# A change to a kernel

A Trainium2 kernel in raw Bass. Each change is traced through the code before it is run; then its result is given, and at the end why.

## The inputs

From the reference program:

~~~python
D_MODEL = 1024
BATCH = 1
SEQ = 512
DEPTH = 2
MIX_WIDTH = D_MODEL
A_HEADS = 4
A_HEAD_DIM = MIX_WIDTH // 2 // A_HEADS
A_WIDTH = A_HEADS * A_HEAD_DIM
B_HEADS = 4
B_HEAD_DIM = MIX_WIDTH // 2 // B_HEADS
B_WIDTH = B_HEADS * B_HEAD_DIM
IN_AB = A_WIDTH + 2 * B_WIDTH
CONV_WIDTH = 31
POOL_WINDOWS = (2, 4, 8, 16)
C_GROUPS = len(POOL_WINDOWS)
C_GROUP_DIM = D_MODEL // C_GROUPS
D_FF = int(math.ceil((8 * D_MODEL / 3) / 256) * 256)
N_EVEN = (DEPTH + 1) // 2
N_ODD = DEPTH // 2
RMS_EPS = 1e-6
LN_EPS = 1e-5
GRID_W = 64
CTX_LEN = 256
N_MIXERS = 2
BLOCK = 128
WINDOW = 128
HEAD_DIM = 64
A_HEADS_2 = D_MODEL // HEAD_DIM
A_KV_HEADS = max(1, A_HEADS_2 // 8)
B_HEADS_2 = D_MODEL // (2 * HEAD_DIM)
D_FF_2 = 4 * D_MODEL
N_MOD = 6
ROPE_BASE = 10000.0
SUBLN_EPS = 1e-5
NEG_INF = -1e30
DEEPNORM_ALPHA = (2 * DEPTH) ** 0.25
DEEPNORM_BETA = (8 * DEPTH) ** -0.25
N_A_LAYERS = (DEPTH + 1) // 2
N_B_LAYERS = DEPTH // 2
_drawn_inputs = setup_inputs
def setup_inputs(seed=0):
    out = dict(first_inputs(seed))
    for name, value in second_inputs(seed + 1).items():
        if name != "x":
            out[name + "_2"] = value
    return out
def setup_inputs(seed=0):
    import zlib
    import numpy as np
    out = dict(_drawn_inputs(seed))
    spreads = {}
    factors = {'conv_b': 3.7,
     'conv_ln_b': 7.282,
     'ctx_2': 3.409,
     'b_ada_2': 3.13,
     'a_wq_2': 5.403,
     'a_wk_2': 5.316,
     'a_sink_2': 8.0,
     'b_lq1_2': 64.0,
     'b_lk1_2': 64.0,
     'b_lq2_2': 8.0,
     'b_lk2_2': 64.0,
     'b_subln_g_2': 8.0}
    for name, (base, spread) in spreads.items():
        noise = np.random.default_rng([zlib.crc32(name.encode()), seed]).standard_normal(out[name].shape)
        drawn = base * np.exp(spread * noise) if base else spread * noise
        out[name] = __import__('jax').numpy.asarray(drawn.astype(out[name].dtype))
    for name, factor in factors.items():
        out[name] = (out[name] * factor).astype(out[name].dtype)
    return out
~~~

## The kernel

This version passes the check below. Parts that the changes do not touch are left out, as marked.

~~~python
import math
from contextlib import ExitStack
import numpy as np
import concourse.bass as bass
import concourse.mybir as mybir
F32 = mybir.dt.float32
F32R = mybir.dt.float32r
BF16 = mybir.dt.bfloat16
ALU = mybir.AluOpType
ACT = mybir.ActivationFunctionType
AX_X = mybir.AxisListType.X
P = 128
D = 1024
KT = D // P
T = 512
C = 256
TT = T + C
# ... lines 18 to 21 left out
NTT = TT // P
# ... lines 23 to 28 left out
HPAD = T + 2 * PADP
# ... lines 30 to 46 left out
UNITS = [(e, n, h) for e in range(2) for n in Q_TILES for h in range(4)]
# ... lines 48 to 52 left out
X_ONLY = [(0, T)]
# ... lines 54 to 80 left out
def build(nc, ins, out):
    ctx = ExitStack()
    with ctx:
# ... lines 84 to 86 left out
        def share(signal, phases):
            before = 0
            for phase, n in phases.items():
                shared[f"{phase}_{signal}"] = (signal, before)
                before += n
        with_ctx = ["l1", "l2"]
        norms = ["n1", "n2", "n3", "n4", "n5", "l1", "l2", "l3", "l4"]
# ... lines 94 to 101 stand in the diff
        share("m", {"n5": 2 * KT, "l1": 2 * KT, "l2": 2 * KT, "l3": KT})
        share("mu", {n: 1 for n in norms[5:]})
        share("d", {"l1": 2 * KT, "l2": 2 * KT, "l3": KT, "l4": KT})
        share("res", {"n5": KT, "l1": KT, "l2": KT, "l3": KT, "l4": KT})
        for kind, steps in (("ff", FF_IT), ("ml", ML_IT)):
            pair = (kind + "0", kind + "1")
            for signal in ("silu" if kind == "ff" else "relu", "mul", "hi", "h"):
                for n, phase in enumerate(pair):
                    shared[f"{phase}_{signal}"] = (f"{kind}_{signal}", 2 * steps * n)
            for n, phase in enumerate(pair):
# ... lines 112 to 119 left out
        def sem(name):
            name = shared.get(name, (name, 0))[0]
            if name not in sems:
                sems[name] = ctx.enter_context(nc.semaphore(name))
            return sems[name]
        def when(name, count):
            return sem(name), count + shared.get(name, (name, 0))[1]
        def block_used(b):
            return when("w_used", 2 * b + 2)
        X = sb("X", [P, KT, TT])
# ... lines 130 to 135 left out
        tmp = sb("tmp", [P, 4, TT])
        std = sb("std", [P, TT])
        std_r = nc.alloc_sbuf_tensor_at("std_r", [P, TT], F32R, offset=nc.sbuf_base - 4 * TT)
        rstd = sb("rstd", [P, TT])
        rstd_r = nc.alloc_sbuf_tensor_at("rstd_r", [P, TT], F32R, offset=nc.sbuf_base - 4 * TT)
        vec = sb("vec", [P, N_VEC])
        ident = sb("ident", [P, P])
        ones = sb("ones", [P, P])
        epsr = sb("epsr", [P, 3])
        modT = sb("modT", [P, 2, N_MOD * KT, 2])
        s1 = sb("s1", [P, 4, KT, 2])
        s2 = sb("s2", [P, 4, KT, 2])
        rg = sb("rg", [P, 4, KT])
        rb = sb("rb", [P, 4, KT])
        csil = sb("csil", [P, KT, 2])
        sel4 = sb("sel4", [4, 2])
# ... lines 152 to 157 stand in the diff
        arena_at = nc.sbuf_base - 4 * ARENA
        def carve(at, *shape):
            n = int(np.prod(shape))
            assert at + n <= ARENA, (at, shape)
            a = arena[:, at:at + n]
# ... lines 163 to 223 left out
        ps = ctx.enter_context(nc.psum_tensor("ps", [P, 8, 512], F32))
        psf = ps[:, :, :].rearrange("p b n -> p (b n)")
        def window(n):
            return (max(0, n - 1), min(QT, n + 2)) if n < QT else (0, 0)
        def keys(n):
            return [*range(*window(n)), *range(QT, NTT)]
# ... lines 230 to 232 left out
        def mod(layer, which, k, src):
            return modT[:, layer, which * KT + k, src:src + 1]
        block = ctx.enter_context(nc.Block())
        @block.sync
        def _(sp):
            def load_small(name, dst):
                sp.dma_start(dst, ins[name]).then_inc(sem("small"), 16)
            def load(b, slot, half):
                sp.dma_start(raw[:, slot, half * HALF:(half + 1) * HALF],
                             ins["stream"][b, :, half * HALF:(half + 1) * HALF]).then_inc(sem(f"raw{slot}{half}"), 16)
            for h in range(2):
                sp.dma_start(X[:, 4 * h:4 * h + 4, 0:T], ins["xT"][:, 4 * h:4 * h + 4, :]).then_inc(sem(f"x{h}"), 16)
            sp.dma_start(vec[:, :], ins["vec"]).then_inc(sem("vec"), 16)
            for b in range(RING):
                for half in range(2):
                    load(b, b, half)
            load_small("sel4", sel4[:, :])
            load_small("csd", csd)
            load_small("fmap", fmap)
            sp.dma_start(dft.rearrange("p a b c -> p (a b c)"), ins["dft"]).then_inc(sem("dft"), 16)
            sp.dma_start(ident[:, :], ins["ident"]).then_inc(sem("tables"), 16)
            sp.dma_start(X[:, :, T:TT], ins["ctxT"]).then_inc(sem("tables"), 16)
            with sp.Fori(1, N_BLOCKS // RING) as i:
                for s in range(RING):
                    for half in range(2):
                        sp.wait_ge(*when("w_used", 2 * RING * i + (2 * (s - RING) + half + 1)))
                        load(RING * i + s, s, half)
            for b in range(N_BLOCKS // RING * RING, N_BLOCKS):
                for half in range(2):
                    sp.wait_ge(*when("w_used", 2 * (b - RING) + half + 1))
                    load(b, b % RING, half)
            for h in range(2):
                sp.wait_ge(*when("l4_res", 4 * h + 4))
                sp.dma_start(out[:, 4 * h:4 * h + 4, :], X[:, 4 * h:4 * h + 4, 0:T]).then_inc(sem("stored"), 16)
            sp.wait_ge(*when("stored", 32))
        @block.gpsimd
        def _(pool):
# ... lines 270 to 294 left out
        def _(pe):
            def product(dst, cols, b, off, rhs, k, kn):
                mm = None
                for w, part in ((whi, 0), (whi, 1), (wlo, 0)):
                    for c, (c0, n) in enumerate(cols):
                        mm = pe.matmul(dst[c], w[:, b % RING, off:off + P], rhs(k, part, c0, n),
                                       start=(k == 0 and w is whi and part == 0), stop=(k == kn - 1 and w is wlo))
                return mm
            def a_rhs(k, part, c0, n):
                return (Ahi, Alo)[part][:, k, c0:c0 + n]
            def h_rhs(slot):
                return lambda k, part, c0, n: (hhi, hlo)[part][:, slot, k, c0:c0 + n]
            def columns(name, blocks, cols, dsts, ready=None):
                for k in range(KT):
                    if ready:
                        pe.wait_ge(*when(ready, k + 1))
                    for n, (b, at) in enumerate(blocks):
                        if k % 4 == 0:
                            pe.wait_ge(*when("w_split", 2 * b + (k // 4 + 1)))
                        for j in range(2):
                            mm = product(dsts[2 * n + j], cols, at, k * 256 + j * P, a_rhs, k, KT)
                            if j == 0 and k == KT - 1:
                                mm.then_inc(sem(name), 1)
                            if j == 1 and k == 3 and n == 0:
# ... lines 319 to 335 stand in the diff
                    for c, (c0, n) in enumerate(cols):
# ... lines 337 to 343 stand in the diff
                slots = 8 // len(cols)
                dst = [[ps[:, (j % slots) * len(cols) + c, 0:n] for c, (_, n) in enumerate(cols)] for j in range(8)]
                blocks = [(b0 + i, b0 + i) for i in range(4)]
                for i in ((0, 2, 3) if ready else range(4)):
                    both = bool(ready) and i == 0
                    if 2 * i + 2 > slots:
                        pe.wait_ge(*when(f"{name}_evac", 2 * i + 2 - slots))
# ... lines 351 to 357 stand in the diff
            columns("win_done", win[2:3], X_ONLY, banks[4:6])
            columns("win_done", win[3:4], X_ONLY, banks[6:8])
            pe.wait_ge(*when("u", 2))
            columns("win_done", win[4:5], X_ONLY, banks[0:2])
            columns("win_done", win[5:6], X_ONLY, banks[2:4])
            pe.wait_ge(*when("small", 16 * N_SMALL))
# ... lines 364 to 367 left out
            for h in range(HEADS_A):
# ... lines 369 to 375 left out
                for t in range(QT):
                    mm = pe.matmul(psf[:, zb + t * 256:zb + (t + 1) * 256], pf[:, h, t * P:(t + 1) * P], csm[:, h, :],
# ... lines 378 to 388 left out
            for h in range(4):
                pe.wait_ge(*when("conv", h + 1))
                pe.matmul(ps[:, 4 + h, :], ones[:, :], conv[:, h, :], start=True, stop=True).then_inc(sem("cmu"), 1)
            for h in range(4):
# ... lines 393 to 395 left out
                pe.matmul(ps[:, h, :], ones[:, :], tmp[:, h, 0:T], start=True, stop=True).then_inc(sem("cvar"), 1)
# ... lines 397 to 503 left out
            def turned(u, t):
# ... lines 505 to 629 left out
            for h in range(8):
                pe.wait_ge(*when("oB_sq", h + 1))
                for t in range(QT):
                    mm = pe.matmul(ps[:, 4, h * QT + t:h * QT + t + 1], tmp[:, h % 4, t * P:(t + 1) * P], ones[:, 0:1],
# ... lines 634 to 636 left out
            for h in range(8):
                if h >= 4:
                    pe.wait_ge(*when("oB_n", h - 3))
                for t in range(QT):
                    mm = pe.matmul(ps[:, 4 + h % 4, t * P:(t + 1) * P],
                                   hnorm[:, 1, h * QT + t:h * QT + t + 1].to_broadcast([P, P]), ident[:, :], start=True, stop=True)
                mm.then_inc(sem("oB_b"), 1)
            dense("woB", B_WOB, X_ONLY, "OB_split")
            layernorm("l3", X_ONLY, "woB_evac", 0)
            mlp(1, "ml1", X_ONLY, "l3_out")
            layernorm("l4", X_ONLY, "ml1_dfree", 8 * ML_IT)
        @block.scalar
        def _(act):
            def copy(dst, src, scale=1.0):
                return act.activation(dst, src, ACT.Copy, scale=scale)
            def norm_squares(name, src, ready, before, each, width):
                for k in range(KT):
                    if ready == "x":
                        act.wait_ge(*when(f"x{k // 4}", 16))
                    else:
                        act.wait_ge(*when(ready, before + each * (k + 1)))
# ... lines 658 to 668 stand in the diff
                    copy(Ahi[:, k, 0:width], src(k)).then_inc(sem(f"{name}_hi"), 1)
            def normed(k):
# ... lines 671 to 677 stand in the diff
                for k in range(KT):
                    act.wait_ge(*when(f"{name}_m", len(cols) * (k + 1)))
                    for c, (c0, n) in enumerate(cols):
                        mm = act.activation(Ahi[:, k, c0:c0 + n], modin[:, k % 2, c0:c0 + n], ACT.Identity, bias=s2[:, use, k, c:c + 1])
                    mm.then_inc(sem(f"{name}_hi"), 1)
# ... lines 683 to 689 stand in the diff
                    act.wait_ge(*when(f"{name}_y", k + 1))
                    bias = v("ln2_b", KT + k) if use is None else rb[:, use, k:k + 1]
                    act.activation(X[:, k, 0:width], X[:, k, 0:width], ACT.Identity, bias=bias).then_inc(sem(f"{name}_res"), 1)
            act.wait_ge(*when("setup", 4))
            rms("n1", 0, "x", 0)
            act.wait_ge(*when("lam", 2))
            act.activation(lamt[:, 2:4], lamt[:, 0:2], ACT.Exp).then_inc(sem("lam"), 1)
            for t, j in enumerate((2, 3, 6, 7)):
# ... lines 698 to 701 left out
                act.activation(tmp[:, t, 0:T], ps[:, j, :], ACT.Sigmoid).then_inc(sem("sig"), 1)
            act.wait_ge(*when("csm_done", 1))
            for c in range(2):
                copy(csm[:, :, c * P:(c + 1) * P], ps[:, 4 + c, :].rearrange("p (h e) -> p h e", h=HEADS_A)).then_inc(sem("csm"), 1)
            for h in range(HEADS_A):
# ... lines 707 to 711 left out
                copy(pf[:, h, :], ps[:, h, :]).then_inc(sem("pf"), 1)
            def fourier_mid(h):
# ... lines 714 to 717 left out
                copy(zz[:, h % 2, :], psf[:, zb:zb + 1024]).then_inc(sem("z"), 1)
            def fourier_out(h):
                act.wait_ge(*when("y_done", h + 1))
                copy(Ahi[:, h, 0:T], ps[:, h, :]).then_inc(sem("mix_hi"), 1)
# ... lines 722 to 731 left out
            copy(c4[:, :, 0:2], csil[:, :, :]).then_inc(sem("c4"), 1)
            for h in range(4):
                act.wait_ge(*when("cd", h + 1))
                act.activation(tmp[:, h, 0:T], conv[:, h, :], ACT.Square).then_inc(sem("csq"), 1)
            for h in range(4):
                act.wait_ge(*when("cvar", h + 1))
                act.activation(pf[:, h, :], ps[:, h, :], ACT.Sqrt, scale=1.0 / P, bias=epsr[:, 1:2]).then_inc(sem("cstd"), 1)
            for h in range(4):
                act.wait_ge(*when("cy", h + 1))
                act.activation(tmp[:, h, 0:T], conv[:, h, :], ACT.Silu, bias=v("conv_ln_b", h)).then_inc(sem("csilu"), 1)
            for h in range(4):
                act.wait_ge(*when("csilu", h + 1))
                copy(Ahi[:, 4 + h, 0:T], tmp[:, h, 0:T]).then_inc(sem("mix_hi"), 1)
            def swiglu(f, name):
                B0 = B_FF[f]
                def rows(b_a, gap):
                    for e in range(2):
                        act.wait_ge(*block_used(b_a + gap * e))
                        copy(arow[:, e, :], ps[0:4, 6 + e, 0:256]).then_inc(sem(f"{name}_arow"), 1)
                def step(i, b, slot, first):
                    rows(b, 1 if first else 2)
                    for j in range(2):
# ... lines 754 to 759 left out
                        act.activation(tmp[:, 2 + j, 0:T], ps[:, j, :], ACT.Silu).then_inc(sem(f"{name}_silu"), 1)
                    for j in range(2):
                        act.wait_ge(*when(f"{name}_mul", 2 * i + j + 1))
                        copy(hhi[:, slot, j, 0:T], tmp[:, j, 0:T]).then_inc(sem(f"{name}_hi"), 1)
# ... lines 764 to 770 left out
            rms("n2", 0, "wout_evac", 0)
            act.dma_start(icnt.rearrange("p a b -> p (a b)"), ins["icnt"]).then_inc(sem("icnt"), 16)
            swiglu(0, "ff0")
            rms("n3", 0, "ff0_dfree", 8 * FF_IT, split=False)
            for k in range(KT):
                act.wait_ge(*when("pool_y", k // 2 + 1))
                copy(Ahi[:, k, 0:T], tmp[:, k % 4, 0:T]).then_inc(sem("pool_hi"), 1)
            rms("n4", 0, "pool_evac", 0)
            for name, dst in (("cosq", cosq), ("sinq", sinq), ("masks", masks.rearrange("p a k -> p (a k)"))):
                act.dma_start(dst, ins[name]).then_inc(sem("tables"), 16)
            swiglu(1, "ff1")
            rms("n5", 0, "ff1_dfree", 8 * FF_IT, split=False)
            split_hi_modulated("n5", 0, X_CTX)
            def swap_halves(swap, slot, src, scale):
                for q in range(4):
                    mm = copy(swap[32 * q:32 * q + 32, slot, :], src[32 * (q ^ 1):32 * (q ^ 1) + 32, :], scale)
                return mm
            act.wait_ge(*when("tables", 16 * 5))
            copy(maskb[:, 0, :], ident[:, :]).then_inc(sem("maskb"), 1)
            copy(maskb[:, 1:3, :], masks).then_inc(sem("maskb"), 1)
            for j in range(2):
                if j:
                    act.wait_ge(*block_used(B_KV))
                else:
                    act.wait_ge(*when("kvA_done", 1))
                bank = 4 + 2 * j
                copy(kd[:, j, T:TT], ps[:, bank + 1, 0:C])
                swap_halves(swapA, j, ps[:, bank, :], 1.0).then_inc(sem("kvA_swap"), 1)
            act.wait_ge(*block_used(B_KV + 1))
            copy(vT[:, 0:T], ps[:, 0, :])
            copy(vT[:, T:TT], ps[:, 1, 0:C]).then_inc(sem("kvA_evac"), 1)
            for j in range(8):
# ... lines 803 to 806 left out
                bank = 2 * (j % 4)
                copy(O[:, j, T:TT], ps[:, bank + 1, 0:C], SCALE)
# ... lines 809 to 812 left out
                swap_halves(swapA, j % 2, ps[:, bank, :], SCALE).then_inc(sem("qA_swap"), 1)
            act.sem_inc(sem("ptA"), 2)
            act.sem_inc(sem("sA_free"), 2)
            with act.Fori(0, 2) as g:
                def take_query(e, h):
                    half = slice(DH * (h % 2), DH * (h % 2) + DH)
                    copy(qs[4 * e + h][half], O[half, bass.ds(4 * g + (2 * e + h // 2), 1), :].rearrange("p a t -> p (a t)")).then_inc(sem("qs_hi"), 1)
                act.wait_ge(*when("qA_evac", 8))
                copy(kh[:, :], kd[:, bass.ds(g, 1), :].rearrange("p a t -> p (a t)")).then_inc(sem("ks_hi"), 1)
                for h in range(4):
                    take_query(0, h)
                def take_turned(u):
# ... lines 825 to 832 left out
                    copy(ptA[u // 4 % 2][:, 0:nk, h * P:(h + 1) * P],
                         psf[:, four:four + nk * P].rearrange("p (t q) -> p t q", t=nk)).then_inc(sem("ptA"), 1)
# ... lines 835 to 849 left out
            for k in range(KT):
                if k == 0:
                    act.wait_ge(*when("oA", 25))
                copy(Ahi[:, k, :], O[:, k, :]).then_inc(sem("OA_hi"), 1)
            layernorm("l1", X_CTX, 2, 1)
            def mlp(l, name, cols):
                B0 = B_ML[l]
                width = sum(n for _, n in cols)
                def step(i, b_u, slot, first):
# ... lines 859 to 868 left out
                    for j in range(2):
                        act.wait_ge(*when(f"{name}_mul", 2 * i + j + 1))
                        copy(hhi[:, slot, j, 0:width], tmp[:, j, 0:width]).then_inc(sem(f"{name}_hi"), 1)
# ... lines 872 to 880 left out
            with act.Fori(0, 4) as st:
                b = 3 * st + B_QKV
                def swapped(src, scale, nth):
                    act.wait_ge(*when("qkB", 4 * st + nth + 1))
                    swap_halves(swapB, nth % 2, src, scale).then_inc(sem("swB"), 1)
# ... lines 886 to 898 left out
                def key_swap(m):
# ... lines 900 to 905 left out
                    copy(rot[:, m, T:TT], ps[:, 7, 0:C]).then_inc(sem("qkB_free1"), 1)
# ... lines 907 to 916 left out
                for t in range(NTT):
# ... lines 918 to 921 left out
                    copy(vB[:, t, :], ps[:, 4 + t % 2, 0:256]).then_inc(sem("vB"), 1)
                for u in range(10):
                    if 1 <= u < 9:
                        act.wait_ge(*when("denB", 16 * st + 2 * u - 1))
                        p0 = probB[(u - 1) % 3]
                        copy(p0, p0, sm[:, (u - 1) % 4, 4:5]).then_inc(sem("p0B"), 1)
                    if u < 8:
                        act.wait_ge(*when("turnB", 8 * st + u + (2 if u < 2 else 1)))
                        for t in range(2):
# ... lines 931 to 933 left out
                            act.activation((probB2[u % 2] if t else probB[u % 3]), psf[:, a:a + TT], ACT.Exp, bias=c[:, t:t + 1],
                                           accum_out=c[:, 2 + t:3 + t]).then_inc(sem("sB_free"), 1)
                    if u >= 2:
# ... lines 937 to 939 left out
                        copy(aT[:, :, n * P:(n + 1) * P],
                             psf[:, 4 * 512:4 * 512 + TT].rearrange("p (t q) -> p t q", t=NTT)).then_inc(sem("aT"), 1)
            for h in range(8):
                act.wait_ge(*when("oB_t", 2 * h + 2))
                act.activation(tmp[:, h % 4, 0:T], tmp[:, h % 4, 0:T], ACT.Square).then_inc(sem("oB_sq"), 1)
            act.wait_ge(*when("oB_flag", 1))
            act.activation(hnorm[:, 1, :], ps[:, 4, 0:8 * QT], ACT.Sqrt, scale=1.0 / P, bias=epsr[:, 2:3]).then_inc(sem("oB_std"), 1)
            for h in range(8):
                act.wait_ge(*when("oB_n", h + 1))
                copy(Ahi[:, h, 0:T], O[:, h, 0:T]).then_inc(sem("OB_hi"), 1)
            layernorm("l3", X_ONLY, 2, 3)
            mlp(1, "ml1", X_ONLY)
            layernorm("l4", X_ONLY, 2, None)
        @block.vector
        def _(dve):
# ... lines 955 to 969 stand in the diff
                    if k >= 1:
                        split_lo(f"{name}_out", f"{name}_hi", k - 1, tmp[:, (k - 1) % 4, 0:T], T)
            def modulated(name, k, use, c, c0, n):
                if k >= 2 and c == 0:
                    dve.wait_ge(*when(f"{name}_out", k - 1))
                dve.scalar_tensor_tensor(out=modin[:, k % 2, c0:c0 + n], in0=X[:, k, c0:c0 + n], scalar=s1[:, use, k, c:c + 1],
                                         in1=rstd[:, c0:c0 + n], op0=ALU.mult, op1=ALU.mult).then_inc(sem(f"{name}_m"), 1)
            def split_lo_modulated(name, k, use, cols):
                dve.wait_ge(*when(f"{name}_hi", k + 1))
                for c, (c0, n) in enumerate(cols):
                    mm = dve.scalar_tensor_tensor(out=Alo[:, k, c0:c0 + n], in0=modin[:, k % 2, c0:c0 + n],
                                                  scalar=s2[:, use, k, c:c + 1], in1=Ahi[:, k, c0:c0 + n],
                                                  op0=ALU.add, op1=ALU.subtract)
                mm.then_inc(sem(f"{name}_out"), 1)
            def layernorm(name, cols, bank, use):
                width = sum(n for _, n in cols)
                dve.wait_ge(*when(f"{name}_mu", 1))
                for k in range(KT):
                    for c, (c0, n) in enumerate(cols):
# ... lines 989 to 995 stand in the diff
                            for c, (c0, n) in enumerate(cols):
                                modulated(name, k, use, c, c0, n)
                        if k >= 1:
                            split_lo_modulated(name, k - 1, use, cols)
                    dve.wait_ge(*when(f"{name}_m", len(cols) * KT))
                for k in range(KT):
                    gain = v("ln2_g", KT + k) if use is None else rg[:, use, k:k + 1]
                    dve.scalar_tensor_tensor(out=X[:, k, 0:width], in0=X[:, k, 0:width], scalar=gain, in1=rstd[:, 0:width],
                                             op0=ALU.mult, op1=ALU.mult).then_inc(sem(f"{name}_y"), 1)
            dve.memset(ones[:, :], 1.0).then_inc(sem("setup"), 1)
            for i, e in enumerate((RMS_EPS, LN_EPS, LN_EPS * SUB_SCALE * SUB_SCALE)):
                dve.memset(epsr[:, i:i + 1], e).then_inc(sem("setup"), 1)
# ... lines 1008 to 1011 left out
            products = rstd[:, T:T + 2 * DH].rearrange("p (i d) -> p i d", i=2)
            dve.tensor_tensor(products, pairs[:, :, 0], pairs[:, :, 1], ALU.mult).then_inc(sem("lam"), 1)
            dve.wait_ge(*when("lam", 1))
            dve.tensor_reduce(lamt[:, 0:2], products, AX_X, ALU.add).then_inc(sem("lam"), 1)
            rms("n1", ("mix_g", 0))
# ... lines 1017 to 1019 left out
            dve.tensor_scalar(lamt[:, 5:6], lamt[:, 4:5], LAM_INIT, -1.0, ALU.add, ALU.mult).then_inc(sem("lam"), 1)
# ... lines 1021 to 1023 left out
            for first in (0, 2):
# ... lines 1025 to 1030 left out
                for t in pair:
                    dve.tensor_scalar(conv[:, t, :], upad[:, t, 0:T], vec[:, w + t * TAPS:w + t * TAPS + 1], v("conv_b", t),
                                      ALU.mult, ALU.add).then_inc(sem("tap"), 1)
                taps = first * (TAPS - 1)
                with dve.Fori(1, TAPS - 1) as tap:
                    for t in pair:
                        dve.wait_ge(*when("tap", 2 * tap + (taps + t - first - 1)))
                        dve.scalar_tensor_tensor(out=conv[:, t, :], in0=upad[:, t, bass.ds(tap, T)],
                                                 scalar=vec[:, bass.ds(tap + (w + t * TAPS), 1)], in1=conv[:, t, :],
                                                 op0=ALU.mult, op1=ALU.add).then_inc(sem("tap"), 1)
                for t in pair:
                    last = w + t * TAPS + TAPS - 1
                    dve.wait_ge(*when("tap", taps + 2 * (TAPS - 1) + t - first - 1))
                    dve.scalar_tensor_tensor(out=conv[:, t, :], in0=upad[:, t, TAPS - 1:TAPS - 1 + T], scalar=vec[:, last:last + 1],
                                             in1=conv[:, t, :], op0=ALU.mult, op1=ALU.add).then_inc(sem("conv"), 1)
# ... lines 1046 to 1049 left out
            for h in range(4):
                dve.wait_ge(*when("cmu", h + 1))
                dve.scalar_tensor_tensor(out=conv[:, h, :], in0=ps[:, 4 + h, :], scalar=-1.0 / P, in1=conv[:, h, :],
                                         op0=ALU.mult, op1=ALU.add).then_inc(sem("cd"), 1)
            for h in range(4):
                dve.wait_ge(*when("cstd", h + 1))
                dve.reciprocal(pf[:, h, :], pf[:, h, :]).then_inc(sem("crstd"), 1)
# ... lines 1057 to 1062 left out
            for j in range(8):
# ... lines 1064 to 1067 left out
                dve.tensor_tensor(X[:, j, 0:T], ps[:, j, :], X[:, j, 0:T], ALU.add).then_inc(sem("wout_evac"), 1)
            def swiglu(f, name):
                B0 = B_FF[f]
                dve.sem_inc(sem(f"{name}_dfree"), 8)
                def mods(pair):
                    dve.wait_ge(*when(f"{name}_sel", pair + 1))
                    a = _cols["b_ada"][0] + f * 2 * N_MOD * KT
                    dve.tensor_tensor(modT[:, f, bass.ds(4 * pair, 4), :].rearrange("p k s -> p (k s)"), ps[:, 6, 0:8],
                                      vec[:, bass.ds(8 * pair + a, 8)], ALU.add).then_inc(sem(f"{name}_ada"), 1)
                def hidden(i, b_u, j, first=False):
# ... lines 1078 to 1084 left out
                    dve.tensor_tensor(tmp[:, j, 0:T], ps[:, 2 + j, :], tmp[:, 2 + j, 0:T], ALU.mult).then_inc(sem(f"{name}_mul"), 1)
# ... lines 1086 to 1089 left out
                def add_down(i, b_d, m):
# ... lines 1091 to 1095 left out
                    dve.tensor_tensor(X[:, m, 0:T], ps[:, 4 + m % 2, :], X[:, m, 0:T], ALU.add).then_inc(sem(f"{name}_dfree"), 1)
# ... lines 1097 to 1113 left out
                    step(i, B0 + 4 + 5 * i, (i + 1) % 3)
                mods(FF_IT)
                for m in range(KT):
                    add_down(FF_IT - 1, B0 + FF_BLOCKS - 1, m)
            rms("n2", ("ffn_g", 0))
# ... lines 1119 to 1125 stand in the diff
            n_win = 0
            for g in range(5):
                if g < 4:
                    dve.wait_ge(*when("hp", 2 + 2 * g + 2))
                    if g:
                        dve.wait_ge(*when("pool_y", g))
                    src, width = hp[:, 2 * g:2 * g + 2, :], HPAD
                    for d in range(g + 1):
                        dst = (pa, pb)[d % 2]
                        width -= 1 << d
                        if d:
                            dve.wait_ge(*when("win", n_win))
                        dve.tensor_tensor(dst[:, :, 0:width], src[:, :, 0:width], src[:, :, 1 << d:(1 << d) + width],
                                          ALU.add).then_inc(sem("win"), 1)
                        n_win += 1
                        src = dst
# ... lines 1142 to 1144 left out
                    for m in range(2):
                        dve.tensor_tensor(other[:, m, 0:T], src[:, m, start:start + T], icnt[:, g, :], ALU.mult).then_inc(sem("win"), 1)
# ... lines 1147 to 1157 left out
            for j in range(8):
# ... lines 1159 to 1162 left out
                dve.scalar_tensor_tensor(out=X[:, j, 0:T], in0=ps[:, 4 + j % 4, :], scalar=v("pool_scale", j), in1=X[:, j, 0:T],
                                         op0=ALU.mult, op1=ALU.add).then_inc(sem("pool_evac"), 1)
            rms("n4", ("ffn_g", KT))
# ... lines 1166 to 1170 left out
            for use, (layer, shift, gain, bias) in enumerate(uses):
                sc = modT[:, layer, (shift + 1) * KT:(shift + 2) * KT, :]
                dve.tensor_scalar(s1[:, use, :, :], sc, 1.0, None, ALU.add).then_inc(sem("mods"), 1)
                dve.tensor_scalar(rg[:, use, :], v(*gain, KT), ALPHA, None, ALU.mult).then_inc(sem("mods"), 1)
                if bias:
                    dve.tensor_scalar(rb[:, use, :], v(*bias, KT), ALPHA, None, ALU.mult).then_inc(sem("mods"), 1)
# ... lines 1177 to 1179 left out
            for use, (layer, shift, gain, bias) in enumerate(uses[1:], 1):
                for src in range(2):
                    dve.tensor_tensor(s2[:, use, :, src], s1[:, use, :, src], v(*bias, KT), ALU.mult).then_inc(sem("mods"), 1)
            dve.wait_ge(*when("mods", 18))
            for use, (layer, shift, gain, bias) in enumerate(uses):
                if bias:
                    dve.tensor_tensor(s2[:, use, :, :], s2[:, use, :, :], modT[:, layer, shift * KT:(shift + 1) * KT, :],
                                      ALU.add).then_inc(sem("mods"), 1)
                for src in range(2 if bias else 1):
# ... lines 1189 to 1195 stand in the diff
                    dve.tensor_scalar(modin[:, k % 2, T:TT], X[:, k, T:TT], s1[:, 0, k, 1:2], None, ALU.mult).then_inc(sem("n5_m"), 1)
                if k >= 1:
                    split_lo_modulated("n5", k - 1, 0, X_CTX)
            dve.wait_ge(*when("n5_m", 2 * KT))
            for k in range(KT):
                dve.tensor_scalar(X[:, k, T:TT], X[:, k, T:TT], ALPHA, None, ALU.mult)
                dve.scalar_tensor_tensor(out=X[:, k, 0:T], in0=X[:, k, 0:T], scalar=rg[:, 0, k:k + 1], in1=rstd[:, 0:T],
                                         op0=ALU.mult, op1=ALU.mult).then_inc(sem("n5_res"), 1)
            def rotate(dst, src, scale, half, plain_sem, rot_sem, out_sem):
                dve.scalar_tensor_tensor(out=dst, in0=src, scalar=scale, in1=cosq, op0=ALU.mult,
# ... lines 1206 to 1209 left out
                dve.tensor_tensor(dst, dst, half, ALU.add).then_inc(sem(out_sem), 1)
            def move(dst, src):
                return dve.tensor_scalar(dst, src, 1.0, None, ALU.mult)
# ... lines 1213 to 1216 left out
            dve.tensor_copy(vA.rearrange("p t d -> p (t d)"), psf[:, 4 * 512:4 * 512 + TT]).then_inc(sem("vA"), 1)
# ... lines 1218 to 1224 left out
            with dve.Fori(0, 2) as g:
# ... lines 1226 to 1238 left out
                def take_values(four):
                    e, n, _ = UNITS[4 * four]
# ... lines 1241 to 1245 left out
                for u in range(N_UNITS + LEAD + 4):
# ... lines 1247 to 1256 left out
                    if DVE_LAG <= u < N_UNITS + DVE_LAG:
                        c = sm[:, (u - DVE_LAG) % 8, :]
                        dve.wait_ge(*when("sA_free", N_UNITS * g + u - DVE_LAG + 3))
                        dve.reciprocal(c[:, 2:3], c[:, 1:2]).then_inc(sem("denA"), 1)
# ... lines 1261 to 1276 left out
            def mlp(l, name, cols):
                B0 = B_ML[l]
                width = sum(n for _, n in cols)
                dve.sem_inc(sem(f"{name}_dfree"), 8)
                def hidden(i, j, first=False):
# ... lines 1282 to 1285 left out
                    dve.tensor_tensor(tmp[:, j, 0:width], r, r, ALU.mult).then_inc(sem(f"{name}_mul"), 1)
# ... lines 1287 to 1323 left out
            with dve.Fori(0, 4) as st:
                def turned(r, bank, scale, free):
# ... lines 1326 to 1353 left out
                def divisors(u):
# ... lines 1355 to 1357 left out
                    dve.reciprocal(c[:, 4:6], c[:, 2:4]).then_inc(sem("denB"), 1)
                    dve.wait_ge(*when("denB", 2 * unit + 1))
                    dve.tensor_tensor(c[:, 6:7], c[:, 5:6], lamt[:, 5:6], ALU.mult).then_inc(sem("denB"), 1)
                def finish(u):
# ... lines 1362 to 1365 left out
                    dve.scalar_tensor_tensor(out=p0, in0=p1, scalar=sm[:, u % 4, 6:7], in1=p0, op0=ALU.mult,
                                             op1=ALU.add).then_inc(sem("pB"), 1)
# ... lines 1368 to 1386 left out
            for h in range(8):
                if h >= 4:
                    dve.wait_ge(*when("oB_ms", h - 3))
                dve.tensor_scalar(tmp[:, h % 4, 0:T], O[:, h, 0:T], SUB_SCALE, SUB_CLAMP, ALU.mult, ALU.min).then_inc(sem("oB_t"), 1)
                dve.wait_ge(*when("oB_t", 2 * h + 1))
                dve.tensor_scalar(tmp[:, h % 4, 0:T], tmp[:, h % 4, 0:T], -SUB_CLAMP, None, ALU.max).then_inc(sem("oB_t"), 1)
            dve.wait_ge(*when("oB_ms", 8))
            dve.tensor_scalar(hnorm[:, 0, :], ps[:, 4, 0:8 * QT], SUB_OVER, None, ALU.is_lt).then_inc(sem("oB_flag"), 1)
            dve.wait_ge(*when("oB_std", 1))
            dve.reciprocal(hnorm[:, 1, :], hnorm[:, 1, :]).then_inc(sem("oB_r"), 1)
            dve.wait_ge(*when("oB_r", 1))
            dve.wait_ge(*when("oB_flag", 1))
            dve.tensor_tensor(hnorm[:, 1, :], hnorm[:, 1, :], hnorm[:, 0, :], ALU.mult).then_inc(sem("oB_r"), 1)
# ... lines 1400 to 1407 left out
            for j in range(8):
# ... lines 1409 to 1412 left out
                dve.scalar_tensor_tensor(out=X[:, j, 0:T], in0=ps[:, j, :], scalar=mod(1, 2, j, 0), in1=X[:, j, 0:T],
                                         op0=ALU.mult, op1=ALU.add).then_inc(sem("woB_evac"), 1)
# ... lines 1415 to 1417 left out
def constants():
# ... lines 1419 to 1432 left out
    row = np.repeat(np.arange(T // 64, dtype=f), 64)
# ... lines 1434 to 1491 left out
def kernel(**inputs):
# ... lines 1493 to 1502 left out
    ins = {n: nc.dram_tensor(f"in_{n}", x.shape, F32, kind="ExternalInput").ap() for n, x in arrays.items()}
# ... lines 1504 to 1507 left out
~~~

## The check

Each version is built for the chip and then run in the instruction-level simulator with its race detector on. The run must end, and the outputs must be finite and agree with the reference within bounds. A version can fail by a data race, a semaphore race, a deadlock, NaN or inf, wrong values, a read of memory that it has not written, or a refusal by the build. The simulator fills memory that was never written with NaN and refuses most reads of bytes that still belong to an earlier tile.

## Change 1, to the kernel above

~~~diff
--- before.py
+++ after.py
@@ -94,8 +94,8 @@
         tiles = {n: KT for n in norms}
         share("sq", tiles)
         share("sum", tiles)
-        share("std", {n: 2 if n in with_ctx else 1 for n in norms})
-        share("rstd", {n: 1 for n in norms})
+        for signal in ("total", "std", "rstd", "turned", "row"):
+            share(signal, {n: 1 for n in norms})
         share("y", {n: KT for n in norms if n not in ("n3", "n5")})
         for signal in ("hi", "out"):
             share(signal, {n: KT for n in norms if n not in ("n3", "l4")})
@@ -152,6 +152,7 @@
         lamt = sb("lamt", [P, 8])
         sm = sb("sm", [P, 8, 8])
         hnorm = sb("hnorm", [P, 2, 8 * QT])
+        norm_cols = hnorm[:, :, 0:NTT]
         maskb = sb("maskb", [P, 3, P], BF16)
         ARENA = 16128
         arena = sb("arena", [P, ARENA])
@@ -319,17 +320,20 @@
                                 mm.then_inc(sem("w_used"), 1)
                             if j == 1 and k == KT - 1:
                                 mm.then_inc(sem("w_used"), 2 if n else 1)
-            def column_sums(name, bank, cols, src, src_ready):
+            def deviations(name, bank, width):
                 for k in range(KT):
-                    pe.wait_ge(*when(src_ready, k + 1))
-                    for c, (c0, n) in enumerate(cols):
-                        mm = pe.matmul(ps[:, bank + c, 0:n], ones[:, :], src(k)[:, c0:c0 + n],
-                                       start=(k == 0), stop=(k == KT - 1))
-                    mm.then_inc(sem(name), 1)
-            def squares(k):
-                return tmp[:, k % 4, :]
-            def rms(name, bank=0):
-                column_sums(f"{name}_sum", bank, X_ONLY, squares, f"{name}_sq")
+                    pe.wait_ge(*when(f"{name}_sq", k + 1))
+                    for t in range(width // P):
+                        mm = pe.matmul(ps[:, bank, t * KT + k:t * KT + k + 1], tmp[:, k % 4, t * P:(t + 1) * P], ones[:, 0:1],
+                                       start=True, stop=True)
+                    mm.then_inc(sem(f"{name}_sum"), 1)
+                pe.wait_ge(*when(f"{name}_rstd", 1))
+                for t in range(width // P):
+                    mm = pe.matmul(psf[:, bank * 512 + t * P:bank * 512 + (t + 1) * P],
+                                   norm_cols[:, 1, t:t + 1].to_broadcast([P, P]), ident[:, :], start=True, stop=True)
+                mm.then_inc(sem(f"{name}_turned"), 1)
+            def rms(name):
+                deviations(name, 0, T)
             def layernorm(name, cols, x_ready, x_before, bank=0):
                 for k in range(KT):
                     pe.wait_ge(*when(x_ready, x_before + k + 1))
@@ -337,7 +341,7 @@
                         mm = pe.matmul(ps[:, bank + c, 0:n], ones[:, :], X[:, k, c0:c0 + n],
                                        start=(k == 0), stop=(k == KT - 1))
                 mm.then_inc(sem(f"{name}_mu"), 1)
-                column_sums(f"{name}_sum", bank + 2, cols, squares, f"{name}_sq")
+                deviations(name, bank + 2, sum(n for _, n in cols))
             def done(mm, name, ends_block):
                 mm.then_inc(sem("w_used" if ends_block else name), 2 if ends_block else 1)
             def dense(name, b0, cols, ready, first_two=True):
@@ -351,7 +355,7 @@
                     columns(f"{name}_done", blocks[i:i + 1 + both], cols, dst[2 * i:], ready if both else None)
             pe.wait_ge(*when("setup", 1))
             rms("n1")
-            pe.wait_ge(*when("n1_std", 1))
+            pe.wait_ge(*when("n1_row", 1))
             win = [(B_WIN + i, B_WIN + i) for i in range(6)]
             banks = [[ps[:, j, :]] for j in range(8)]
             columns("win_done", win[0:2], X_ONLY, banks[0:4], "n1_out")
@@ -658,11 +662,12 @@
                     if k >= 4:
                         act.wait_ge(*when(f"{name}_sum", k - 3))
                     act.activation(tmp[:, k % 4, 0:width], src[:, k, 0:width], ACT.Square).then_inc(sem(f"{name}_sq"), 1)
-            def norm_std(name, bank, cols, eps):
-                act.wait_ge(*when(f"{name}_sum", KT))
-                for c, (c0, n) in enumerate(cols):
-                    act.activation(std[:, c0:c0 + n], ps[:, bank + c, 0:n], ACT.Sqrt, scale=1.0 / D,
-                                   bias=epsr[:, eps:eps + 1]).then_inc(sem(f"{name}_std"), 1)
+            def norm_std(name, bank, width, eps):
+                act.wait_ge(*when(f"{name}_total", 1))
+                act.activation(norm_cols[:, 1, 0:width // P], norm_cols[:, 0, 0:width // P], ACT.Sqrt, scale=1.0 / D,
+                               bias=epsr[:, eps:eps + 1]).then_inc(sem(f"{name}_std"), 1)
+                act.wait_ge(*when(f"{name}_turned", 1))
+                copy(rstd[:, 0:width], psf[:, bank * 512:bank * 512 + width]).then_inc(sem(f"{name}_row"), 1)
             def split_hi(name, src, ready, each, width):
                 for k in range(KT):
                     act.wait_ge(*when(ready, each * (k + 1)))
@@ -671,7 +676,7 @@
                 return tmp[:, k % 4, 0:T]
             def rms(name, bank, ready, before, split=True):
                 norm_squares(name, X, ready, before, 1, T)
-                norm_std(name, bank, X_ONLY, 0)
+                norm_std(name, bank, T, 0)
                 if split:
                     split_hi(name, normed, f"{name}_y", 1, T)
             def split_hi_modulated(name, use, cols):
@@ -683,7 +688,7 @@
             def layernorm(name, cols, bank, use):
                 width = sum(n for _, n in cols)
                 norm_squares(name, X, f"{name}_d", 0, len(cols), width)
-                norm_std(name, bank, cols, 1)
+                norm_std(name, bank, width, 1)
                 if use is not None:
                     split_hi_modulated(name, use, cols)
                 for k in range(KT):
@@ -955,15 +960,19 @@
             def split_lo(out_sem, hi_sem, k, src, width):
                 dve.wait_ge(*when(hi_sem, k + 1))
                 dve.tensor_tensor(Alo[:, k, 0:width], src, Ahi[:, k, 0:width], ALU.subtract).then_inc(sem(out_sem), 1)
-            def norm_rstd(name, n_std, width):
-                dve.wait_ge(*when(f"{name}_std", n_std))
-                dve.reciprocal(rstd[:, 0:width], std[:, 0:width]).then_inc(sem(f"{name}_rstd"), 1)
-                dve.wait_ge(*when(f"{name}_rstd", 1))
+            def norm_rstd(name, bank, width):
+                n = width // P
+                dve.wait_ge(*when(f"{name}_sum", KT))
+                dve.tensor_reduce(norm_cols[:, 0, 0:n], ps[:, bank, 0:n * KT].rearrange("p (t k) -> p t k", t=n), AX_X,
+                                  ALU.add).then_inc(sem(f"{name}_total"), 1)
+                dve.wait_ge(*when(f"{name}_std", 1))
+                dve.reciprocal(norm_cols[:, 1, 0:n], norm_cols[:, 1, 0:n]).then_inc(sem(f"{name}_rstd"), 1)
+                dve.wait_ge(*when(f"{name}_row", 1))
             def scaled(name, k, g, dst, width=T):
                 return dve.scalar_tensor_tensor(out=dst, in0=X[:, k, 0:width], scalar=v(g[0], g[1] + k),
                                                 in1=rstd[:, 0:width], op0=ALU.mult, op1=ALU.mult)
             def rms(name, g):
-                norm_rstd(name, 1, T)
+                norm_rstd(name, 0, T)
                 for k in range(KT + 1):
                     if k < KT:
                         scaled(name, k, g, tmp[:, k % 4, 0:T]).then_inc(sem(f"{name}_y"), 1)
@@ -989,7 +998,7 @@
                         dve.scalar_tensor_tensor(out=X[:, k, c0:c0 + n], in0=ps[:, bank + c, 0:n], scalar=-1.0 / D,
                                                  in1=X[:, k, c0:c0 + n], op0=ALU.mult, op1=ALU.add).then_inc(sem(f"{name}_d"), 1)
                 dve.wait_ge(*when(f"{name}_d", len(cols) * KT))
-                norm_rstd(name, len(cols), width)
+                norm_rstd(name, bank + 2, width)
                 if use is not None:
                     for k in range(KT + 1):
                         if k < KT:
@@ -1119,7 +1128,7 @@
             swiglu(0, "ff0")
             for a in (0, PADP + T):
                 dve.memset(hp[:, :, a:a + PADP], 0.0).then_inc(sem("hp"), 1)
-            norm_rstd("n3", 1, T)
+            norm_rstd("n3", 0, T)
             for k in range(KT):
                 scaled("n3", k, ("mix_g", KT), hp[:, k, PADP:PADP + T]).then_inc(sem("hp"), 1)
             dve.wait_ge(*when("icnt", 16))
@@ -1189,7 +1198,7 @@
                     dve.tensor_tensor(s1[:, use, :, src], s1[:, use, :, src], v(*gain, KT), ALU.mult).then_inc(sem("mods"), 1)
             dve.wait_ge(*when("mods", 28))
             dve.wait_ge(*when("tables", 16 * 5))
-            norm_rstd("n5", 1, T)
+            norm_rstd("n5", 0, T)
             for k in range(KT + 1):
                 if k < KT:
                     modulated("n5", k, 0, 0, 0, T)
~~~

### Trace

1. Hunks in order.
 - Sharing table: `total`, `std`, `rstd`, `turned`, `row`, each with one increment per norm (`std` was 1 or 2).
 - Buffers: `norm_cols = hnorm[:, :, 0:NTT]`, an alias of `hnorm`, with NTT = 768/128 = 6.
 - PE: `column_sums`/`squares` replaced by `deviations`, which touches `tmp`, `ones`, `norm_cols`, `ident`, and PSUM bank 0 (rms) or 2 and 3 (layernorm).
 - PE layernorm calls `deviations(name, bank + 2, width)`. After n1, PE waits for `n1_row` instead of `n1_std`.
 - ACT: `norm_std` works on six columns at most, then copies PSUM into `rstd` and increments `row`. Its callers pass a width.
 - DVE: `norm_rstd` reduces PSUM into `norm_cols[:, 0]`, takes the reciprocal in `norm_cols[:, 1]`, then waits for `row`. Callers pass 0 or `bank + 2`.

2. Semaphore counts. `share` gives n1 offset 0, n2 offset 1, and so on through nine norms. Each signal is incremented once per norm: `total` by the reduce, `std` by one activation, `rstd` by the reciprocal, `turned` by the last matmul, `row` by the copy. For n1 the waits are 1, 1, 1, 1, 1; for n5 they are 5; for l4 they are 9. Every producer is a single engine. The counts agree, and no wait for the old `std` value of 2 remains in the printed lines.

3. Do the waits form a cycle? PE waits `sq` 1..8 and increments `sum` 1..8. DVE waits `sum` 8 and gives `total`. ACT waits `total` and gives `std`. DVE waits `std` and gives `rstd`. PE waits `rstd` and gives `turned`. ACT waits `turned` and gives `row`. DVE waits `row`. ACT's squares for k >= 4 wait `sum` k-3, which PE reaches without `rstd`. The chain is a line, so there is no deadlock.

4. Shapes and arithmetic of the sums. For k = 0, t = 0 the stationary operand is `tmp[:, 0, 0:128]`, the moving one is `ones[:, 0:1]`, and the output is `ps[:, bank, 0:1]`: token on the partition, sum over 128 features. For k = 7, t = 3 the column is 31; with width 768, t = 5 gives column 47. All lie within one bank of 512. Each matmul has `start=True`. The Trainium skill, in its PSUM page, says this clears the bits of the bank and not the data, so neighbouring columns keep their values; nothing accumulates. The reduce views `0:n*KT` as (t, k) and adds over k, which yields the total per token. Correct.

5. Shapes of the turn. The output is sum over p of `norm_cols[p, 1, t] * ident[p, q]`, that is, rstd of token t*128+q on every partition. For bank 2 and t = 3 the range is 1408..1535, the end of bank 2; t = 4 and t = 5 fall in bank 3. No matmul crosses a bank. The value is right provided `ident` holds the identity.

6. Does the turn overwrite sums that are still being read? `deviations` waits `rstd`, which follows `std`, which follows `total`, which the reduce increments on completion. Closed by `pe.wait_ge(*when(f"{name}_rstd", 1))`. That chain also keeps PE and DVE apart on the bank.

7. `norm_cols` between norms and against the oB use. The next norm's reduce writes plane 0 after `sum` 8 of that norm; ACT's read of plane 0 was ordered by the earlier `std` wait on DVE. ACT writes plane 1 after the new `total`, which follows new PE matmuls, and MATMULs complete in program order, so the earlier turn has finished reading. The oB matmuls read `hnorm[:, 1, ...]` before l3's matmuls on PE, so the same reasoning covers l3.

8. `rstd` now has ACT as writer. In n1 ACT writes `rstd[:, 0:512]`, while the `products` scratch occupies columns from 512 upward, so they are disjoint. DVE reads `rstd` only after `row`. Old readers, such as `scaled` of the previous norm, sit earlier in the DVE queue, and their results (`y`, `hp`) are consumed before later X updates and squares. No fault shows.

9. New read: who writes `ident`, and who waits for it? The only printed write is in the sync block: `sp.dma_start(ident[:, :], ins["ident"]).then_inc(sem("tables"), 16)`. It is queued after two X loads, `vec`, 2·RING weight halves, `sel4`, `csd`, `fmap` and `dft`. A reader needs an order after that DMA, which signals `tables`.

10. PE's path to the first read: `pe.wait_ge(*when("setup", 1))`, then `rms("n1")`, which is `deviations("n1", 0, 512)`. Its waits are `n1_sq` 1..8 and `n1_rstd` 1. `setup` is incremented by DVE memsets of `ones` and `epsr`. `n1_sq` comes from ACT after `setup` 4 and `x0`, `x1`. `n1_rstd` comes from DVE after `n1_sum` and `n1_std`. None of these printed waits names `tables`.

11. Could another engine carry the order? The printed waits on `tables` are ACT's `16 * 5` before `maskb` and DVE's `16 * 5` before n5. The value 80 needs three DMAs that ACT issues after n4, so neither can precede n1. The DVE lines 1008 to 1011 are left out and could in principle hold a wait; the printed lines give none. Does the sync queue order it? The `x0` and `x1` DMAs come first, and the DMA page says DMAs are not ordered by sharing an engine or queue; besides, an earlier completion says nothing about a later transfer. The `n1` columns that wait for weights come after the turn.

12. What the old code did: its n1 used only `ones` and `tmp`, so `ident` was first needed in much later phases. The change moves its first reader to the start of the kernel. The turn for t = 0..3 of n1 therefore reads 128 by 128 words that an unordered DMA writes. n2, n3 and n4 come before the printed `tables` waits as well. If the DMA is still behind the weight halves, the words are NaN and NaN would run into `rstd`.

13. Remaining places. `epsr[:, 0:1]` and `ones[:, 0:1]` are covered by `setup`. The reduce takes one PSUM input and writes SBUF, which is legal. ACT's copy of 768 columns spans banks 2 and 3, both written before `turned`. PE then reuses bank 0 after `n1_row`, and `y`/`out` follow `row` elsewhere.

14. Weighing. One fault stands: PE's read of `ident` in n1 against the sync engine's DMA write, with no semaphore between them in the printed lines, on every schedule. Whether the bytes have arrived depends on timing, so NaN or an unwritten read is the second possibility, while the missing order is there regardless. A data race is forecast.

Verdict before the run: it fails with a data race (chance of passing: 5 in 100).

### Result

The version read memory that it had not written, or went out of bounds.

~~~text
RuntimeError: Attempt to read data for sbuf tensor ident (id: 18) accessed memory that's uninitialized
~~~

## Why change 1 failed

Another version passed the same check. Against the failing version:

~~~diff
--- before.py
+++ after.py
@@ -244,6 +244,7 @@
             for h in range(2):
                 sp.dma_start(X[:, 4 * h:4 * h + 4, 0:T], ins["xT"][:, 4 * h:4 * h + 4, :]).then_inc(sem(f"x{h}"), 16)
             sp.dma_start(vec[:, :], ins["vec"]).then_inc(sem("vec"), 16)
+            sp.dma_start(ident[:, :], ins["ident"]).then_inc(sem("ident"), 16)
             for b in range(RING):
                 for half in range(2):
                     load(b, b, half)
@@ -251,7 +252,6 @@
             load_small("csd", csd)
             load_small("fmap", fmap)
             sp.dma_start(dft.rearrange("p a b c -> p (a b c)"), ins["dft"]).then_inc(sem("dft"), 16)
-            sp.dma_start(ident[:, :], ins["ident"]).then_inc(sem("tables"), 16)
             sp.dma_start(X[:, :, T:TT], ins["ctxT"]).then_inc(sem("tables"), 16)
             with sp.Fori(1, N_BLOCKS // RING) as i:
                 for s in range(RING):
@@ -354,6 +354,7 @@
                         pe.wait_ge(*when(f"{name}_evac", 2 * i + 2 - slots))
                     columns(f"{name}_done", blocks[i:i + 1 + both], cols, dst[2 * i:], ready if both else None)
             pe.wait_ge(*when("setup", 1))
+            pe.wait_ge(*when("ident", 16))
             rms("n1")
             pe.wait_ge(*when("n1_row", 1))
             win = [(B_WIN + i, B_WIN + i) for i in range(6)]
@@ -790,7 +791,8 @@
                 for q in range(4):
                     mm = copy(swap[32 * q:32 * q + 32, slot, :], src[32 * (q ^ 1):32 * (q ^ 1) + 32, :], scale)
                 return mm
-            act.wait_ge(*when("tables", 16 * 5))
+            act.wait_ge(*when("tables", 16 * 4))
+            act.wait_ge(*when("ident", 16))
             copy(maskb[:, 0, :], ident[:, :]).then_inc(sem("maskb"), 1)
             copy(maskb[:, 1:3, :], masks).then_inc(sem("maskb"), 1)
             for j in range(2):
@@ -1197,7 +1199,7 @@
                 for src in range(2 if bias else 1):
                     dve.tensor_tensor(s1[:, use, :, src], s1[:, use, :, src], v(*gain, KT), ALU.mult).then_inc(sem("mods"), 1)
             dve.wait_ge(*when("mods", 28))
-            dve.wait_ge(*when("tables", 16 * 5))
+            dve.wait_ge(*when("tables", 16 * 4))
             norm_rstd("n5", 0, T)
             for k in range(KT + 1):
                 if k < KT:
~~~

The change gives `ident` a reader inside n1. `deviations` multiplies by `ident[:, :]` in its turn, and before that PE has waited, in the printed lines, only on `setup`, `n1_sq` and `n1_rstd`. The only printed write of `ident` is a sync-queue DMA issued after the X, `vec` and ring weight loads, `sel4`, `csd`, `fmap` and `dft`, signalled on `tables`. No printed wait before n1's turn names `tables`; ACT and DVE wait for 80 there only around n5, since three of the five increments come from DMAs ACT issues after n4. So the turn reached `ident` before its DMA had landed and the simulator refused the unwritten bytes. The message names the tensor, not the instruction; but the change adds only the turns as readers of `ident`, and n1's is the first of them in PE's queue, so had it found `ident` written, the later ones would have too.

The repair moves the load to just after `vec`, gives it its own semaphore, and adds `pe.wait_ge(*when("ident", 16))` before `rms("n1")`. That wait is the cure; the earlier position only shortens it. The `16 * 4` counts match the four DMAs left on `tables`, and ACT's new wait keeps its read of `ident` ordered.

The deciding rule comes from the DMA page: data has landed only at the full semaphore count, and queue order is no substitute. A chip could be harmed too: the matmul could take stale SBUF into `rstd`. No chip run is shown.

The trace in hindsight. Steps 9 to 12 found the cause; step 14 went wrong in its label: "the missing order is there regardless. A data race is forecast." It assumed that a missing order is reported as a race ahead of anything else. Step 12 had already stated the other outcome, "If the DMA is still behind the weight halves", and step 14 itself named an unwritten read, but only as "the second possibility". The printed code points to that outcome: the `ident` DMA is queued after all ring halves and `dft`, while the printed waits before n1's turn name no DMA but `x0` and `x1`, so the read very likely comes first. The stated check refuses reads of unwritten memory, and this is `ident`'s first write in the kernel.

Step 12 also said the words "are NaN and NaN would run into `rstd`"; the simulator refused the read instead. Step 13 ran layernorm's copy over banks 2 and 3 for 768 columns, which is right for l1 and l2; l3 and l4 use 512. No second fault was named.

To carry over. When a change gives a DMA-loaded constant an earlier reader, find a wait on that DMA's full semaphore count on the path to the new first read. Where the load is queued behind large transfers and is the buffer's first write, expect the simulator to refuse an unwritten read rather than report a race.
